# A change to a kernel

A Trainium2 kernel in raw Bass. Each change is traced through the code before it is run; then its result is given, and at the end why.

## The inputs

From the reference program:

~~~python
D_MODEL = 1024
BATCH = 1
SEQ = 256
DEPTH = 2
CHUNK = 64
N_MIXERS = 2
N_GLA_LAYERS = (DEPTH + 1) // 2
N_LRU_LAYERS = DEPTH // 2
EPS = 1e-6
GLA_HEADS = 4
GLA_DK = D_MODEL // 2 // GLA_HEADS
GLA_DV = D_MODEL // GLA_HEADS
GLA_QK = GLA_HEADS * GLA_DK
GLA_VD = GLA_HEADS * GLA_DV
GLA_GATE_RANK = 16
GLA_GATE_TAU = 16.0
GLA_IN = 2 * GLA_QK + 2 * GLA_VD + GLA_GATE_RANK
LRU_WIDTH = D_MODEL
LRU_BLOCKS = 4
LRU_BLOCK_W = LRU_WIDTH // LRU_BLOCKS
CONV_W = 4
LRU_C = 8.0
N_EXPERTS = 16
N_GROUPS = 4
EXPERTS_PER_GROUP = N_EXPERTS // N_GROUPS
TOP_K = 2
D_EXPERT = 512
DEPTH_2 = 1
GRID_W = 64
CTX_LEN = 256
CONV_W_2 = 3
M_HEADS = 4
M_HEAD_DIM = 128
M_WIDTH = M_HEADS * M_HEAD_DIM
M_CHUNK = 64
A_HEADS = 4
A_SUB_DIM = 64
A_V_DIM = 2 * A_SUB_DIM
A_WIDTH = A_HEADS * A_V_DIM
Q_BLOCK = 128
ROPE_BASE = 10000.0
ROPE_FREQS = A_SUB_DIM // 4
S_HEADS = 8
S_HEAD_DIM = 64
S_WIDTH = S_HEADS * S_HEAD_DIM
S_GROUPS = 2
S_STATE = 128
S_CHUNK = 64
D_FF = 2816
N_BRANCH = 3
N_MOD = 6
def setup_inputs(seed=0):
    out = dict(first_inputs(seed))
    for name, value in second_inputs(seed + 1).items():
        if name != "x":
            out[name + "_2"] = value
    return out
def setup_inputs(seed=0):
    import zlib
    import numpy as np
    out = dict(_drawn_inputs(seed))
    spreads = {}
    factors = {'lru_b_r': 8.0,
     'lru_b_i': 8.0,
     'norm1_g_2': 3.977,
     'norm2_g_2': 3.55,
     'm_conv_b_2': 64.0,
     'm_igate_b_2': 48.711,
     'm_norm_g_2': 8.0,
     'a_qnorm_g_2': 8.0,
     'a_knorm_g_2': 8.0,
     'a_lambda_2': 8.0,
     'a_subln_g_2': 8.0,
     's_conv_b_2': 8.0,
     's_d_2': 64.0,
     's_norm_g_2': 6.748}
    for name, (base, spread) in spreads.items():
        noise = np.random.default_rng([zlib.crc32(name.encode()), seed]).standard_normal(out[name].shape)
        drawn = base * np.exp(spread * noise) if base else spread * noise
        out[name] = __import__('jax').numpy.asarray(drawn.astype(out[name].dtype))
    for name, factor in factors.items():
        out[name] = (out[name] * factor).astype(out[name].dtype)
    return out
~~~

## The kernel

This version passes the check below. Parts that the changes do not touch are left out, as marked.

~~~python
import math
from contextlib import ExitStack
import numpy as np
import concourse.bass as bass
from concourse import mybir
F32 = mybir.dt.float32
ALU = mybir.AluOpType
ACT = mybir.ActivationFunctionType
AX = mybir.AxisListType.X
P = 128
D = 1024
KT = D // P
T = 256
TT = T // P
TC = 512
EPS = 1e-6
EXPERTS, GROUPS, D_EXPERT = 16, 4, 512
FT = D_EXPERT // P
GLA_H, GLA_CHUNK, GLA_DV = 4, 64, 256
CHUNKS = T // GLA_CHUNK
M_H, A_H, S_H, SUB = 4, 4, 8, 64
D_FF = 2816
FF_PAIRS = D_FF // 256
LAM_INIT = 0.8 - 0.6 * math.exp(0.0)
U_QK, U_V, U_O, U_G, U_AQ, U_AK, U_AV, U_Z, U_XBC, U_DT, U_MERGE = np.cumsum(
    [0, 1024, 512, 512, 16, 512, 512, 512, 512, 1024, 16]).tolist()
RING = 6
SLOT = 2048
C_ID, C_ONE, C_BLK, C_ROT, C_COS, C_SIN, C_FWD, C_BWD, C_SGN, C_EPS, C_IOTA, C_TRI, C_END = np.cumsum(
# ... lines 30 to 56 left out
VECTORS = [("c", 8), ("c_2", 8), ("c_ctx_2", 8), ("ada_b", 96), ("b_mod_2", 48), ("norm_mix_g", 16),
# ... lines 58 to 62 left out
COL, N_ROWS = {}, 0
# ... lines 64 to 66 left out
ROW_TILES = -(-N_ROWS // P)
class Count:
    def __init__(self):
        self.at = {}
    def __call__(self, sem, by=1):
        self.at[sem.name] = self.at.get(sem.name, 0) + by
        return self.at[sem.name]
    def now(self, sem):
        return self.at.get(sem.name, 0)
class Banks:
    def __init__(self, banks, ready, taken):
        self.banks, self.ready, self.taken, self.n = banks, ready, taken, 0
    def fill(self, pe):
        if self.n >= len(self.banks):
            pe.wait_ge(self.taken, self.n - len(self.banks) + 1)
        return self.banks[self.n % len(self.banks)]
    def read(self, eng):
        eng.wait_ge(self.ready, self.n + 1)
        return self.banks[self.n % len(self.banks)]
    def step(self):
        self.n += 1
def build(nc, A, out):
    f_rows = "(k p) n -> p k n"
    def wide(w, col, kt=KT):
        n = SLOT // kt
        return w[:, col:col + n].rearrange(f_rows, p=P), kt, n
    def tall(w, row):
        return w[row:row + 256, :].rearrange(f_rows, p=P), 2, D
# ... lines 95 to 124 left out
    SLOTS = []
    for what, load in plan():
        SLOTS += [(what, load)] if what != "moe" else [("moe", load)] * (6 * EXPERTS)
    freed = {}
    with ExitStack() as ctx:
        def sb(name, shape):
            return ctx.enter_context(nc.sbuf_tensor(name, shape, F32))
        sems = {}
        def sem(name):
            if name not in sems:
                sems[name] = ctx.enter_context(nc.semaphore(name))
            return sems[name]
        ring = sb("ring", [P, RING, SLOT])
# ... lines 138 to 140 left out
        hh = sb("hh", [P, KT, TC])
        mods = sb("mods", [P, 4, 48])
        gains = sb("gains", [P, 6, KT])
        cond = sb("cond", [P, 24])
        cond_t = sb("cond_t", [P, 24])
        lnt = sb("lnt", [P, TC])
# ... lines 147 to 158 left out
        ROOM = 28200
        work = sb("work", [P, ROOM])
        used = [0, 0]
        def room(*shape):
            n = int(np.prod(shape))
            a = work[:, used[0]:used[0] + n]
            used[0] += n
            assert used[0] <= ROOM, (used, shape)
            if len(shape) == 1:
                return a
            names = "abcd"[:len(shape)]
            return a.rearrange(f"p ({' '.join(names)}) -> p {' '.join(names)}",
                               **{k: v for k, v in zip(names, shape)})
        def again(at=0):
            used[0] = at
        ident, ones = con[:, C_ID:C_ID + P], con[:, C_ONE:C_ONE + P]
# ... lines 175 to 179 left out
        def col(name, j=0, n=1):
            return cols[:, COL[name] + j:COL[name] + j + n]
        banks = [ctx.enter_context(nc.psum_tensor(f"bank{i}", [P, 512], F32))[:, :] for i in range(8)]
        def act_banks():
            return Banks(banks[:4], sem("act_tile_ready"), sem("act_tile_taken"))
        def dve_banks():
            return Banks(banks[4:], sem("dve_tile_ready"), sem("dve_tile_taken"))
# ... lines 187 to 190 left out
        base = used[0]
# ... lines 192 to 195 left out
        again(base)
        e_cb, e_th, e_t1, e_he, e_ct = room(EXPERTS, T), room(2, T), room(T), room(FT, T), room(T)
# ... lines 198 to 201 left out
        side, side_acc, side_raw = room(2, KT, 384), room(9, P), room(EXPERTS + 1, 9)
        again(base)
        mod_acc = room(2, 2, P)
        again(0)
# ... lines 206 to 239 left out
        landed = [sem(f"slot_landed{i}") for i in range(RING)]
# ... lines 241 to 282 left out
        def _(pe):
            c = Count()
            to_act, to_dve = act_banks(), dve_banks()
            slot = [0]
            def weights(what, kt):
                g = slot[0]
                assert SLOTS[g][0] == what, (g, SLOTS[g][0], what)
                pe.wait_ge(landed[g % RING], 16 * (g // RING + 1))
                slot[0] += 1
                return ring[:, g % RING, :].rearrange("p (k n) -> p k n", k=kt)
            def free_slot(sem_, value, back=1):
                freed[slot[0] - back] = (sem_, value)
            def close(banks_, ins):
                ins.then_inc(banks_.ready, 1)
                banks_.step()
            def linear(what, to, rhs, n, kt=KT, tiles=2, width=None):
                w = weights(what, kt)
                for m in range(tiles):
                    ps = to.fill(pe)
                    for k in range(kt):
                        ins = pe.matmul(ps[:, 0:n], w[:, k, m * P:(m + 1) * P], rhs(k), start=k == 0, stop=k == kt - 1)
                    close(to, ins)
                free_slot(to.ready, to.n)
            def by_token(what, to, src, tiles):
                w = weights(what, KT)
                for t in range(tiles):
                    ps = to.fill(pe)
                    for k in range(KT):
                        ins = pe.matmul(ps[:, 0:256], src(k, t), w[:, k, :], start=k == 0, stop=k == KT - 1)
                    close(to, ins)
                free_slot(to.ready, to.n)
            def norm_sum(parts, n, lhs=ones):
                pe.wait_ge(s["norm_sq"], c(s["norm_sq"]))
                ps = to_act.fill(pe)
                for k, part in enumerate(parts):
                    ins = pe.matmul(ps[:, 0:n], lhs, part, start=k == 0, stop=k == len(parts) - 1)
                close(to_act, ins)
# ... lines 320 to 347 left out
            def norm(n=T):
                norm_sum([sq[:, k, 0:n] for k in range(KT)], n)
                pe.wait_ge(s["normed"], c(s["normed"]))
# ... lines 351 to 395 left out
            def side_sums(e):
                pe.wait_ge(sem("side_part"), e + 1)
                pe.wait_ge(sem("hidden_ready"), 4 * e + 3)
                for b in range(3):
                    for i in range(4 * b, min(4 * b + 4, 9)):
                        ins = pe.transpose(banks[b][:, (i - 4 * b) * P:(i - 4 * b + 1) * P], side_acc[:, i, :], ident)
                ins.then_inc(sem("side_turned"), 1)
            def experts(layer):
                norm()
# ... lines 405 to 410 left out
                marks["logits", layer] = to_act.n
                pe.wait_ge(sem("combine"), layer + 1)
                ps = to_dve.fill(pe)
                for t in range(TT):
# ... lines 415 to 427 left out
                for b in range(4):
                    pe.matmul(banks[4 + b][:, :], e_zero[:, 0:P], e_zero[:, :], start=True, stop=False,
                              skip_group_check=True)
                g0, first = slot[0], layer * EXPERTS
                gate_used, gu_ready, down_used = sem("gate_used"), sem("gate_up_ready"), sem("down_used")
                gu_taken, he_ready = sem("gate_up_taken"), sem("hidden_ready")
                def landed_at(j, e):
                    g = g0 + j
                    assert SLOTS[g][0] == "moe"
                    pe.wait_ge(landed[g % RING], 16 * (g // RING + 1) + 16 * e)
                    return ring[:, g % RING, :]
                with pe.Fori(0, EXPERTS) as e:
                    for pair in range(2):
                        for up in range(2):
                            w = landed_at(2 * pair + up, e).rearrange("p (k n) -> p k n", k=KT)
                            for q in range(2):
                                f = 2 * pair + q
                                if not up:
                                    pe.wait_ge(gu_taken, 4 * (e + first) + f + 1)
                                    if layer == 0 and f < 3:
                                        pe.wait_ge(sem("side_read"), 3 * e + f + 1)
                                for k in range(KT):
                                    ins = pe.matmul(banks[f][:, up * T:(up + 1) * T], w[:, k, q * P:(q + 1) * P],
                                                    h(k), start=k == 0, stop=k == KT - 1)
                                if up:
                                    ins.then_inc(gu_ready, 1)
                            if not up:
                                ins.then_inc(gate_used, 1)
                    for pair in range(2):
                        w = landed_at(4 + pair, e).rearrange("p (k n) -> p k n", k=2)
                        for q in range(2):
                            f = 2 * pair + q
                            pe.wait_ge(he_ready, 4 * (e + first) + f + 1)
                            for m in range(KT):
                                ins = pe.matmul(banks[4 + m // 2][:, (m % 2) * T:(m % 2 + 1) * T],
                                                w[:, q, m * P:(m + 1) * P], e_he[:, f, :], start=False, stop=False,
                                                skip_group_check=True)
                        ins.then_inc(down_used, 1)
                        if layer == 0 and pair == 0:
                            side_sums(e)
                if layer == 0:
                    pe.wait_ge(gu_taken, 4 * EXPERTS + 4)
                    pe.wait_ge(sem("side_part"), EXPERTS + 1)
                    pe.wait_ge(sem("side_read"), 3 * EXPERTS + 3)
                    for b in range(3):
                        for i in range(4 * b, min(4 * b + 4, 9)):
                            ins = pe.transpose(banks[b][:, (i - 4 * b) * P:(i - 4 * b + 1) * P], side_acc[:, i, :],
                                               ident)
                    ins.then_inc(sem("side_turned"), 1)
# ... lines 477 to 479 left out
                ins.then_inc(sem("experts_done"), 1)
                slot[0] += 6 * EXPERTS
                last = first + EXPERTS
                for j, (sm, v) in enumerate(((gate_used, 2 * last - 1), (gu_ready, 4 * last - 2),
                                             (gate_used, 2 * last), (gu_ready, 4 * last),
                                             (down_used, 2 * last - 1), (down_used, 2 * last))):
                    freed[slot[0] - 6 + j] = (sm, v)
# ... lines 487 to 539 left out
            pe.wait_ge(sem("m_qk"), 8)
            def products(k_of, q_of):
                for half in range(2):
                    ps = to_dve.fill(pe)
                    for q in range(2):
                        ins = pe.matmul(ps[:, q * T:(q + 1) * T], k_of(2 * half + q), q_of, start=True, stop=True)
                    close(to_dve, ins)
            def spread(to, *rows):
                ps = to.fill(pe)
                for i, (tile, n, r) in enumerate(rows):
                    ins = pe.matmul(ps[:, i * T:(i + 1) * T], ident[0:n, r:r + 1].to_broadcast([n, P]), tile[0:n, :],
                                    start=True, stop=True)
                close(to, ins)
# ... lines 553 to 654 left out
            def down(i, w, g):
                pe.wait_ge(sem("ff_hidden"), 2 * i + 2)
                for q in range(2):
                    for m in range(KT):
                        ins = pe.matmul(banks[4 + m // 2][:, (m % 2) * T:(m % 2 + 1) * T], w[:, q, m * P:(m + 1) * P],
                                        f_he[:, i % 2, q, :], start=False, stop=False, skip_group_check=True)
                ins.then_inc(sem("ff_down_used"), 1)
                freed[g] = (sem("ff_down_used"), i + 1)
# ... lines 663 to 684 left out
        def _(sp):
            def reuse(g):
                if g >= RING:
                    sm, value = freed[g - RING]
                    sp.wait_ge(sm, value)
            def load(g, src, kt, n):
                sp.dma_start(ring[:, g % RING, :].rearrange("p (k n) -> p k n", k=kt), src).then_inc(landed[g % RING], 16)
            def expert(layer, g0, e, j, sl):
                if j < 4:
                    w = A["moe_w_gate"] if j % 2 == 0 else A["moe_w_up"]
                    c0 = 256 * (j // 2)
                    src = w[layer, sl, :, c0:c0 + 256].rearrange("o (k p) n -> p (o k) n", p=P)
                    load(g0 + j, src, KT, 256)
                else:
                    r0 = 256 * (j - 4)
                    src = A["moe_w_down"][layer, sl, r0:r0 + 256, :].rearrange("o (k p) n -> p (o k) n", p=P)
                    load(g0 + j, src, 2, D)
            g = 0
            while g < len(SLOTS):
                what, arg = SLOTS[g]
                if what != "moe":
                    reuse(g)
                    load(g, *arg)
                    g += 1
                    continue
                for j in range(6):
                    reuse(g + j)
                    expert(arg, g, 0, j, slice(0, 1))
                first = arg * EXPERTS
                with sp.Fori(1, EXPERTS) as e:
                    for j, (sm, per, at) in enumerate((("gate_used", 2, 1), ("gate_up_ready", 4, 2),
                                                       ("gate_used", 2, 2), ("gate_up_ready", 4, 4),
                                                       ("down_used", 2, 1), ("down_used", 2, 2))):
                        sp.wait_ge(sem(sm), per * e + (per * (first - 1) + at))
                        expert(arg, g, e, j, bass.ds(e, 1))
                g += 6 * EXPERTS
            for t in range(TT):
                sp.wait_ge(sem("act_tile_taken"), marks["out", t])
                sp.dma_start(out[0, t * P:(t + 1) * P, :], o_tok[:, t, :]).then_inc(sem("stored"), 16)
            sp.wait_ge(sem("stored"), 16 * TT)
        @block.gpsimd
        def _(pool):
            def load(i, cols_):
                w = (ada[1], w_mod)[i]
                pool.dma_start(side[:, i], w[:, cols_].rearrange(f_rows, p=P)).then_inc(sem(f"side_landed{i}"), 16)
            pool.wait_ge(sem("combine"), 1)
            for i in range(2):
                load(i, slice(0, 384))
            with pool.Fori(1, EXPERTS) as e:
                for i in range(2):
                    pool.wait_ge(sem(f"side_used{i}"), e)
                    load(i, bass.ds(e * 384, 384))
        @block.scalar
        def _(act):
            c = Count()
            tiles = act_banks()
            def a(ins, done=s["act_step"]):
                ins.then_inc(done, 1)
                act.wait_ge(done, c(done))
            def take(dst, src=None, func=ACT.Identity, n=T, parts=P, done=None, **kw):
                ps = tiles.read(act)
                view = ps[0:parts, 0:n] if src is None else src(ps)
                act.activation(dst, view, func, **kw).then_inc(tiles.taken, 1)
                tiles.step()
                if done is not None:
                    act.wait_ge(tiles.taken, tiles.n)
            inv_n = [0]
            def inverse(count, n=T, at=0):
                ps = tiles.read(act)
                ins = act.activation(lnt[:, 0:n], ps[:, 0:n], ACT.Ln, bias=eps, scale=1.0 / count)
                ins.then_inc(tiles.taken, 1)
                tiles.step()
                act.wait_ge(tiles.taken, tiles.n)
                a(act.activation(inv[:, inv_n[0] % 4, at:at + n], lnt[:, 0:n], ACT.Exp, scale=-0.5), s["norm_inv"])
                inv_n[0] += 1
            for dst, src in early:
                act.dma_start(dst, src).then_inc(sem("conditions"), 16)
            for dst, src in loads:
                act.dma_start(dst, src, allow_slow_non_contiguous=True).then_inc(s["params"], 16)
            act.wait_ge(sem("cleared"), 1)
            for dst, src in later:
                act.dma_start(dst, src, allow_slow_non_contiguous=True).then_inc(s["params"], 16)
            act.wait_ge(sem("dve_tile_taken"), 1)
            a(act.activation(cond_t[:, :], cols[:, 0:24], ACT.Tanh, scale=0.5), sem("cond_tanh"))
# ... lines 769 to 789 left out
            def experts(layer):
                inverse(D)
                take(r_s, n=32, func=ACT.Tanh, scale=0.5, done=True)
                first = layer * EXPERTS
                with act.Fori(0, EXPERTS) as e:
                    for f in range(FT):
                        act.wait_ge(sem("gate_up_ready"), 4 * (e + first) + f + 1)
                        act.wait_ge(sem("gate_up_taken"), 4 * (e + first) + f + 3)
                        act.activation(e_th[:, f % 2, :], banks[f][:, 0:T], ACT.Tanh, scale=0.5)\
                            .then_inc(sem("gate_tanh"), 1)
# ... lines 800 to 837 left out
            def slot_of(dsts, **kw):
                return lambda: [take(dst, **kw) for dst in dsts]
# ... lines 840 to 916 left out
        def _(dve):
            c = Count()
            tiles = dve_banks()
            def v(ins, done=s["dve_step"]):
                ins.then_inc(done, 1)
                dve.wait_ge(done, c(done))
            def tt(o, i0, i1, op, done=s["dve_step"]):
                v(dve.tensor_tensor(o, i0, i1, op), done)
            def ts(o, i0, s1, s2, op0, op1=None, done=s["dve_step"]):
                if op1 is None:
                    v(dve.tensor_scalar(o, i0, s1, None, op0), done)
                else:
                    v(dve.tensor_scalar(o, i0, s1, s2, op0, op1), done)
            def stt(o, i0, sc, i1, op0, op1, done=s["dve_step"]):
                v(dve.scalar_tensor_tensor(out=o, in0=i0, scalar=sc, in1=i1, op0=op0, op1=op1), done)
            def take():
                return tiles.read(dve)
            def took(ins):
                ins.then_inc(tiles.taken, 1)
                tiles.step()
                dve.wait_ge(tiles.taken, tiles.n)
            inv_n = [0]
            def inverse():
                dve.wait_ge(s["norm_inv"], inv_n[0] + 1)
                i = inv[:, inv_n[0] % 4, :]
                inv_n[0] += 1
                return i
# ... lines 944 to 959 left out
            def mod_sum(j):
                ps = take()
                took(dve.tensor_reduce(mods[:, 0, 2 * j:2 * j + 2], ps[:, 0:256].rearrange("p (m q) -> p m q", m=2),
                                       AX, add))
            for j in range(24):
                assert SLOTS[j][0] == "mod"
                dve.wait_ge(landed[j % RING], 16 * (j // RING + 1))
                w = ring[:, j % RING, :].rearrange("p (k n) -> p k n", k=KT)
                acc = mod_acc[:, j % 2].rearrange("p m q -> p (m q)")
# ... lines 969 to 976 left out
            def all_gains(which):
                for i, (layer, at, g) in enumerate(
                        ((0, 8, col("norm_mix_g", 0, 8)), (0, 32, col("norm_ffn_g", 0, 8)),
                         (1, 8, col("norm_mix_g", 8, 8)), (1, 32, col("norm_ffn_g", 8, 8)),
                         (2, 8, col("norm1_g_2", 0, 8)), (2, 32, col("norm2_g_2", 0, 8)))):
                    if (layer == 0) == (which == 0):
                        stt(gains[:, i, :], mods[:, layer, at:at + 8], 1.0, g, add, mul)
            all_gains(0)
            def norm(gain, shift, sq_=None, src=x, at=T):
                q = sq if sq_ is None else sq_
                tt(q[:, :, 0:T], src[:, :, 0:T], src[:, :, 0:T], mul, done=s["norm_sq"])
                i = inverse()
                for k in range(KT):
                    stt(hh[:, k, at:at + T], src[:, k, 0:T], gain[:, k:k + 1], i[:, 0:T], mul, mul)
                    ts(hh[:, k, at:at + T], hh[:, k, at:at + T], shift[:, k:k + 1], None, add,
                       done=s["normed"] if k == KT - 1 else s["dve_step"])
            def residual(gate):
                for k in range(KT):
                    ps = take()
                    took(dve.scalar_tensor_tensor(out=x[:, k, :], in0=ps[:, 0:T], scalar=gate[:, k:k + 1],
                                                  in1=x[:, k, :], op0=mul, op1=add))
# ... lines 998 to 1049 left out
            def side_read(e):
                one_more = e + 1
                dve.wait_ge(sem("side_turned"), one_more)
                for b in range(3):
                    n = (4, 4, 1)[b]
                    src = banks[b][:, 0:n * P].rearrange("p (m q) -> p m q", m=n)
                    if isinstance(e, int):
                        dst = side_raw[:, e, 4 * b:4 * b + n]
                    else:
                        dst = side_raw[:, bass.ds(e, 1), 4 * b:4 * b + n].rearrange("p o m -> p (o m)")
                    dve.tensor_reduce(dst, src, AX, add).then_inc(sem("side_read"), 1)
            def side_products(e):
                accs = [side_acc[:, 3 * i:3 * i + 3, :].rearrange("p m q -> p (m q)") for i in range(3)]
                for i in range(2):
                    dve.wait_ge(sem(f"side_landed{i}"), 16 * (e + 1))
                    for k in range(KT):
                        w = side[:, i, k, :]
                        for q in ((0,) if i == 0 else (1, 2)):
                            cnd = cond[:, 8 * q + k:8 * q + k + 1]
                            if k == 0:
                                ins = dve.tensor_scalar(accs[q], w, cnd, None, mul)
                            else:
                                dve.wait_ge(sem(f"side_step{q}"), (KT - 1) * e + k)
                                ins = dve.scalar_tensor_tensor(out=accs[q], in0=w, scalar=cnd, in1=accs[q], op0=mul,
                                                               op1=add)
                            if k < KT - 1:
                                ins.then_inc(sem(f"side_step{q}"), 1)
                            elif q == 1:
                                ins.then_inc(sem("side_first"), 1)
                            elif q == 0:
                                ins.then_inc(sem("side_used0"), 1)
                            else:
                                ins.then_inc(sem("side_used1"), 1)
                dve.wait_ge(sem("side_first"), e + 1)
                dve.wait_ge(sem("side_used0"), e + 1)
                dve.wait_ge(sem("side_used1"), e + 1)
                dve.sem_inc(sem("side_part"), 1)
            def experts(layer):
                norm(gains[:, 2 * layer + 1, :], mods[:, layer, 24:32])
                v(dve.memset(e_zero, 0.0))
                dve.wait_ge(sem("act_tile_taken"), marks["logits", layer])
# ... lines 1091 to 1128 left out
                if layer == 0:
                    v(dve.memset(side_acc, 0.0), sem("side_part"))
                    for f in range(3):
                        dve.sem_inc(sem("side_read"), 1)
                if layer == 0:
                    for f in range(FT):
                        dve.sem_inc(sem("gate_up_taken"), 1)
                with dve.Fori(0, EXPERTS) as e:
                    n = 4 * (e + first)
                    for f in range(FT):
                        dve.wait_ge(sem("gate_tanh"), n + (f + 1))
                        dve.scalar_tensor_tensor(out=e_t1, in0=e_th[:, f % 2, :], scalar=1.0, in1=banks[f][:, 0:T],
                                                 op0=add, op1=mul).then_inc(sem("silu2"), 1)
                        dve.wait_ge(sem("silu2"), n + (f + 1))
                        dve.scalar_tensor_tensor(out=e_t1, in0=e_t1, scalar=0.5, in1=banks[f][:, T:TC], op0=mul,
                                                 op1=mul).then_inc(sem("gate_up_taken"), 1)
                        dve.wait_ge(sem("gate_up_taken"), n + (f + 5))
                        dve.tensor_tensor(e_he[:, f, :], e_t1, e_cb[:, bass.ds(e, 1), :].rearrange("p o t -> p (o t)"),
                                          mul).then_inc(sem("hidden_ready"), 1)
                        dve.wait_ge(sem("hidden_ready"), n + (f + 1))
                    if layer == 0:
                        side_read(e)
                        side_products(e)
                if layer == 0:
                    side_read(EXPERTS)
                    dve.wait_ge(sem("side_read"), 3 * EXPERTS + 6)
                    raw = side_raw[:, 1:, :]
# ... lines 1156 to 1160 left out
                    stt(misc[:, 48:56], mods[:, 3, 8:16], 1.0, col("norm1_g_2", 0, 8), add, mul)
                dve.wait_ge(sem("experts_done"), layer + 1)
                for k in range(KT):
                    stt(x[:, k, :], banks[4 + k // 2][:, (k % 2) * T:(k % 2 + 1) * T],
# ... lines 1165 to 1240 left out
            ts(z_e, z_sp, decay[:, 1:2], None, mul)
            def turn(dst, src, parts):
                for q in range(parts):
                    r = slice(32 * q, 32 * q + 32)
                    if q % 2 == 0:
                        v(dve.tensor_copy(dst[r, :], src[r, :]))
                    else:
                        v(dve.tensor_copy(dst[r, 0:T], src[r, 0:T][:, ::-1]))
                        v(dve.tensor_copy(dst[r, T:TC], src[r, T:TC][:, ::-1]))
# ... lines 1250 to 1277 left out
            def conv3(dst, pad, w, b, j, lat_only, done):
                if lat_only:
                    d_, p_ = dst[:, j, T:TC], lambda tap: pad[:, j, 1, tap:tap + T]
                else:
                    d_ = dst[:, j, :].rearrange("p (s t) -> p s t", s=2)
                    p_ = lambda tap: pad[:, j, :, tap:tap + T]
                ts(d_, p_(0), col(w, j), col(b, j), mul, add)
                stt(d_, p_(1), col(w, 8 + j), d_, mul, add)
                stt(d_, p_(2), col(w, 16 + j), d_, mul, add, done=done)
# ... lines 1287 to 1452 left out
_INS = ['x', 'c', 'gla_w_in', 'gla_w_gate_up', 'gla_b_gate', 'gla_norm_g', 'gla_w_out', 'lru_w_in', 'lru_conv_w',
# ... lines 1454 to 1459 left out
def kernel(**inputs):
# ... lines 1461 to 1467 left out
    for name in _INS + ["consts"]:
        a = _np.ascontiguousarray(inputs[name])
        arrays[f"in_{name}_dram"] = a
        args[name] = nc.dram_tensor(f"in_{name}_dram", a.shape, _mybir.dt.from_np(a.dtype), kind="ExternalInput").ap()
    out = nc.dram_tensor("out_0_dram", (1, T, D), F32, kind="ExternalOutput").ap()
# ... lines 1473 to 1476 left out
~~~

## The check

Each version is built for the chip and then run in the instruction-level simulator with its race detector on. The run must end, and the outputs must be finite and agree with the reference within bounds. A version can fail by a data race, a semaphore race, a deadlock, NaN or inf, wrong values, a read of memory that it has not written, or a refusal by the build. The simulator fills memory that was never written with NaN and refuses most reads of bytes that still belong to an earlier tile.

## Change 1, to the kernel above

~~~diff
--- before.py
+++ after.py
@@ -4,6 +4,7 @@
 import concourse.bass as bass
 from concourse import mybir
 F32 = mybir.dt.float32
+F32R = mybir.dt.float32r
 ALU = mybir.AluOpType
 ACT = mybir.ActivationFunctionType
 AX = mybir.AxisListType.X
@@ -24,6 +25,7 @@
 LAM_INIT = 0.8 - 0.6 * math.exp(0.0)
 U_QK, U_V, U_O, U_G, U_AQ, U_AK, U_AV, U_Z, U_XBC, U_DT, U_MERGE = np.cumsum(
     [0, 1024, 512, 512, 16, 512, 512, 512, 512, 1024, 16]).tolist()
+PASSES = ((0, 0), (0, 1), (1, 0))
 RING = 6
 SLOT = 2048
 C_ID, C_ONE, C_BLK, C_ROT, C_COS, C_SIN, C_FWD, C_BWD, C_SGN, C_EPS, C_IOTA, C_TRI, C_END = np.cumsum(
@@ -157,6 +159,11 @@
         d_skip = sb("d_skip", [P, 4])
         misc = sb("misc", [P, 64])
         ROOM = 28200
+        PARTS = (2 * KT + 2 * FT) * T + 4 * SLOT
+        with nc.sbuf_tensor("parts", [P, PARTS], F32R) as parts:
+            h_parts = parts[:, 0:2 * KT * T].rearrange("p (o k t) -> p o k t", o=2, k=KT)
+            he_parts = parts[:, 2 * KT * T:(2 * KT + 2 * FT) * T].rearrange("p (o f t) -> p o f t", o=2, f=FT)
+            w_parts = parts[:, PARTS - 4 * SLOT:PARTS].rearrange("p (b o n) -> p b o n", b=2, o=2)
         work = sb("work", [P, ROOM])
         used = [0, 0]
         def room(*shape):
@@ -193,8 +200,8 @@
         g_z, g_l, g_kt, g_lr = room(4, T), room(4, T), room(TT, 512), room(T)
         g_s, g_o = room(CHUNKS, GLA_H, GLA_DV), room(8, T)
         g_gam = room(4, CHUNKS)
-        again(base)
-        e_cb, e_th, e_t1, e_he, e_ct = room(EXPERTS, T), room(2, T), room(T), room(FT, T), room(T)
+        again(PARTS)
+        e_cb, e_th, e_t1, e_ct = room(EXPERTS, T), room(2, T), room(T), room(T)
         e_zero = room(512)
         r_s, r_sel, r_pair, r_gs, r_gm, r_key, r_km, r_oh = (room(32), room(32), room(8, 6), room(8), room(2), room(8),
                                                              room(2), room(8))
@@ -428,18 +435,18 @@
                 for b in range(4):
                     pe.matmul(banks[4 + b][:, :], e_zero[:, 0:P], e_zero[:, :], start=True, stop=False,
                               skip_group_check=True)
+                pe.wait_ge(sem("h_split"), layer + 1)
                 g0, first = slot[0], layer * EXPERTS
                 gate_used, gu_ready, down_used = sem("gate_used"), sem("gate_up_ready"), sem("down_used")
                 gu_taken, he_ready = sem("gate_up_taken"), sem("hidden_ready")
-                def landed_at(j, e):
-                    g = g0 + j
-                    assert SLOTS[g][0] == "moe"
-                    pe.wait_ge(landed[g % RING], 16 * (g // RING + 1) + 16 * e)
-                    return ring[:, g % RING, :]
+                def split_at(j, e, kt):
+                    assert SLOTS[g0 + j][0] == "moe"
+                    pe.wait_ge(sem("low_ready"), 6 * (e + first) + j + 1)
+                    return [w_parts[:, j % 2, o].rearrange("p (k n) -> p k n", k=kt) for o in range(2)]
                 with pe.Fori(0, EXPERTS) as e:
                     for pair in range(2):
                         for up in range(2):
-                            w = landed_at(2 * pair + up, e).rearrange("p (k n) -> p k n", k=KT)
+                            w = split_at(2 * pair + up, e, KT)
                             for q in range(2):
                                 f = 2 * pair + q
                                 if not up:
@@ -447,21 +454,24 @@
                                     if layer == 0 and f < 3:
                                         pe.wait_ge(sem("side_read"), 3 * e + f + 1)
                                 for k in range(KT):
-                                    ins = pe.matmul(banks[f][:, up * T:(up + 1) * T], w[:, k, q * P:(q + 1) * P],
-                                                    h(k), start=k == 0, stop=k == KT - 1)
+                                    for i, (a_, b_) in enumerate(PASSES):
+                                        ins = pe.matmul(banks[f][:, up * T:(up + 1) * T],
+                                                        w[a_][:, k, q * P:(q + 1) * P], h_parts[:, b_, k, :],
+                                                        start=k == 0 and i == 0, stop=k == KT - 1 and i == 2)
                                 if up:
                                     ins.then_inc(gu_ready, 1)
                             if not up:
                                 ins.then_inc(gate_used, 1)
                     for pair in range(2):
-                        w = landed_at(4 + pair, e).rearrange("p (k n) -> p k n", k=2)
+                        w = split_at(4 + pair, e, 2)
                         for q in range(2):
                             f = 2 * pair + q
                             pe.wait_ge(he_ready, 4 * (e + first) + f + 1)
                             for m in range(KT):
-                                ins = pe.matmul(banks[4 + m // 2][:, (m % 2) * T:(m % 2 + 1) * T],
-                                                w[:, q, m * P:(m + 1) * P], e_he[:, f, :], start=False, stop=False,
-                                                skip_group_check=True)
+                                for a_, b_ in PASSES:
+                                    ins = pe.matmul(banks[4 + m // 2][:, (m % 2) * T:(m % 2 + 1) * T],
+                                                    w[a_][:, q, m * P:(m + 1) * P], he_parts[:, b_, f, :],
+                                                    start=False, stop=False, skip_group_check=True)
                         ins.then_inc(down_used, 1)
                         if layer == 0 and pair == 0:
                             side_sums(e)
@@ -479,11 +489,8 @@
                                     skip_group_check=True)
                 ins.then_inc(sem("experts_done"), 1)
                 slot[0] += 6 * EXPERTS
-                last = first + EXPERTS
-                for j, (sm, v) in enumerate(((gate_used, 2 * last - 1), (gu_ready, 4 * last - 2),
-                                             (gate_used, 2 * last), (gu_ready, 4 * last),
-                                             (down_used, 2 * last - 1), (down_used, 2 * last))):
-                    freed[slot[0] - 6 + j] = (sm, v)
+                for j in range(6):
+                    freed[slot[0] - 6 + j] = (sem("low_ready"), 6 * (first + EXPERTS - 1) + j + 1)
             experts(0)
             norm()
             for j in range(8):
@@ -712,10 +719,8 @@
                     expert(arg, g, 0, j, slice(0, 1))
                 first = arg * EXPERTS
                 with sp.Fori(1, EXPERTS) as e:
-                    for j, (sm, per, at) in enumerate((("gate_used", 2, 1), ("gate_up_ready", 4, 2),
-                                                       ("gate_used", 2, 2), ("gate_up_ready", 4, 4),
-                                                       ("down_used", 2, 1), ("down_used", 2, 2))):
-                        sp.wait_ge(sem(sm), per * e + (per * (first - 1) + at))
+                    for j in range(6):
+                        sp.wait_ge(sem("low_ready"), 6 * e + (6 * (first - 1) + j + 1))
                         expert(arg, g, e, j, bass.ds(e, 1))
                 g += 6 * EXPERTS
             for t in range(TT):
@@ -727,13 +732,38 @@
             def load(i, cols_):
                 w = (ada[1], w_mod)[i]
                 pool.dma_start(side[:, i], w[:, cols_].rearrange(f_rows, p=P)).then_inc(sem(f"side_landed{i}"), 16)
+            def products(i, n):
+                if i == 0:
+                    pool.wait_ge(sem("side_turned"), n)
+                pool.wait_ge(sem(f"side_landed{i}"), 16 * n)
+                for k in range(KT):
+                    w = side[:, i, k, :]
+                    for q in ((0,) if i == 0 else (1, 2)):
+                        cnd, acc = cond[:, 8 * q + k:8 * q + k + 1], side_acc[:, 3 * q:3 * q + 3, :]
+                        acc = acc.rearrange("p m q -> p (m q)")
+                        if k:
+                            pool.wait_ge(sem(f"side_step{q}"), (KT - 1) * n + (k - KT + 1))
+                        if k == 0:
+                            ins = pool.tensor_scalar(acc, w, cnd, None, ALU.mult)
+                        else:
+                            ins = pool.scalar_tensor_tensor(out=acc, in0=w, scalar=cnd, in1=acc, op0=ALU.mult,
+                                                            op1=ALU.add)
+                        done = sem(f"side_step{q}") if k < KT - 1 else sem(f"side_used{q}")
+                        ins.then_inc(done, 1)
+                for q in ((0,) if i == 0 else (1, 2)):
+                    pool.wait_ge(sem(f"side_used{q}"), n)
+                if i:
+                    pool.sem_inc(sem("side_part"), 1)
             pool.wait_ge(sem("combine"), 1)
             for i in range(2):
                 load(i, slice(0, 384))
+            pool.wait_ge(sem("side_part"), 1)
             with pool.Fori(1, EXPERTS) as e:
                 for i in range(2):
-                    pool.wait_ge(sem(f"side_used{i}"), e)
+                    products(i, e)
                     load(i, bass.ds(e * 384, 384))
+            for i in range(2):
+                products(i, EXPERTS)
         @block.scalar
         def _(act):
             c = Count()
@@ -791,12 +821,31 @@
                 inverse(D)
                 take(r_s, n=32, func=ACT.Tanh, scale=0.5, done=True)
                 first = layer * EXPERTS
+                g0 = [i for i, sl in enumerate(SLOTS) if sl[0] == "moe"][layer * 6 * EXPERTS]
+                gate_used, gu_ready, down_used = sem("gate_used"), sem("gate_up_ready"), sem("down_used")
+                def high(j, e):
+                    g = g0 + j
+                    act.wait_ge(landed[g % RING], 16 * (g // RING + 1) + 16 * e)
+                    n = e + first
+                    if j == 0:
+                        act.wait_ge(down_used, 2 * n + 1)
+                    elif j == 1:
+                        act.wait_ge(down_used, 2 * n + 2)
+                    elif j % 2 == 0:
+                        act.wait_ge(gate_used, 2 * n + j // 2)
+                    else:
+                        act.wait_ge(gu_ready, 4 * n + j - 1)
+                    act.activation(w_parts[:, j % 2, 0, :], ring[:, g % RING, :], ACT.Identity)\
+                        .then_inc(sem("high_ready"), 1)
                 with act.Fori(0, EXPERTS) as e:
-                    for f in range(FT):
-                        act.wait_ge(sem("gate_up_ready"), 4 * (e + first) + f + 1)
-                        act.wait_ge(sem("gate_up_taken"), 4 * (e + first) + f + 3)
-                        act.activation(e_th[:, f % 2, :], banks[f][:, 0:T], ACT.Tanh, scale=0.5)\
-                            .then_inc(sem("gate_tanh"), 1)
+                    for j in range(6):
+                        if j in (3, 5):
+                            for f in (j - 3, j - 2):
+                                act.wait_ge(gu_ready, 4 * (e + first) + f + 1)
+                                act.wait_ge(sem("gate_up_taken"), 4 * (e + first) + f + 3)
+                                act.activation(e_th[:, f % 2, :], banks[f][:, 0:T], ACT.Tanh, scale=0.5)\
+                                    .then_inc(sem("gate_tanh"), 1)
+                        high(j, e)
             experts(0)
             inverse(D)
             for j in range(8):
@@ -1058,35 +1107,11 @@
                     else:
                         dst = side_raw[:, bass.ds(e, 1), 4 * b:4 * b + n].rearrange("p o m -> p (o m)")
                     dve.tensor_reduce(dst, src, AX, add).then_inc(sem("side_read"), 1)
-            def side_products(e):
-                accs = [side_acc[:, 3 * i:3 * i + 3, :].rearrange("p m q -> p (m q)") for i in range(3)]
-                for i in range(2):
-                    dve.wait_ge(sem(f"side_landed{i}"), 16 * (e + 1))
-                    for k in range(KT):
-                        w = side[:, i, k, :]
-                        for q in ((0,) if i == 0 else (1, 2)):
-                            cnd = cond[:, 8 * q + k:8 * q + k + 1]
-                            if k == 0:
-                                ins = dve.tensor_scalar(accs[q], w, cnd, None, mul)
-                            else:
-                                dve.wait_ge(sem(f"side_step{q}"), (KT - 1) * e + k)
-                                ins = dve.scalar_tensor_tensor(out=accs[q], in0=w, scalar=cnd, in1=accs[q], op0=mul,
-                                                               op1=add)
-                            if k < KT - 1:
-                                ins.then_inc(sem(f"side_step{q}"), 1)
-                            elif q == 1:
-                                ins.then_inc(sem("side_first"), 1)
-                            elif q == 0:
-                                ins.then_inc(sem("side_used0"), 1)
-                            else:
-                                ins.then_inc(sem("side_used1"), 1)
-                dve.wait_ge(sem("side_first"), e + 1)
-                dve.wait_ge(sem("side_used0"), e + 1)
-                dve.wait_ge(sem("side_used1"), e + 1)
-                dve.sem_inc(sem("side_part"), 1)
             def experts(layer):
                 norm(gains[:, 2 * layer + 1, :], mods[:, layer, 24:32])
                 v(dve.memset(e_zero, 0.0))
+                v(dve.tensor_copy(h_parts[:, 0], hh[:, :, T:TC]))
+                tt(h_parts[:, 1], hh[:, :, T:TC], h_parts[:, 0].bitcast(F32), sub, done=sem("h_split"))
                 dve.wait_ge(sem("act_tile_taken"), marks["logits", layer])
                 ts(r_s, r_s, 1.0, 0.5, add, mul)
                 grp = r_sel.rearrange("p (g i) -> p g i", i=4)
@@ -1133,22 +1158,38 @@
                 if layer == 0:
                     for f in range(FT):
                         dve.sem_inc(sem("gate_up_taken"), 1)
+                    for _ in range(2):
+                        dve.sem_inc(sem("down_used"), 1)
+                def low(j, e):
+                    dve.wait_ge(sem("high_ready"), 6 * (e + first) + j + 1)
+                    dve.tensor_tensor(w_parts[:, j % 2, 1, :], ring[:, (g0 + j) % RING, :],
+                                      w_parts[:, j % 2, 0, :].bitcast(F32), sub).then_inc(sem("low_ready"), 1)
+                def hidden(f, e):
+                    n = 4 * (e + first)
+                    dve.wait_ge(sem("gate_tanh"), n + (f + 1))
+                    dve.scalar_tensor_tensor(out=e_t1, in0=e_th[:, f % 2, :], scalar=1.0, in1=banks[f][:, 0:T],
+                                             op0=add, op1=mul).then_inc(sem("silu2"), 1)
+                    dve.wait_ge(sem("silu2"), n + (f + 1))
+                    dve.scalar_tensor_tensor(out=e_t1, in0=e_t1, scalar=0.5, in1=banks[f][:, T:TC], op0=mul,
+                                             op1=mul).then_inc(sem("gate_up_taken"), 1)
+                    dve.wait_ge(sem("gate_up_taken"), n + (f + 5))
+                    dve.tensor_tensor(e_t1, e_t1, e_cb[:, bass.ds(e, 1), :].rearrange("p o t -> p (o t)"),
+                                      mul).then_inc(sem("hidden_whole"), 1)
+                    dve.wait_ge(sem("hidden_whole"), n + (f + 1))
+                    dve.tensor_copy(he_parts[:, 0, f, :], e_t1).then_inc(sem("hidden_high"), 1)
+                    dve.wait_ge(sem("hidden_high"), n + (f + 1))
+                    dve.tensor_tensor(he_parts[:, 1, f, :], e_t1, he_parts[:, 0, f, :].bitcast(F32),
+                                      sub).then_inc(sem("hidden_ready"), 1)
+                    dve.wait_ge(sem("hidden_ready"), n + (f + 1))
+                g0 = [i for i, sl in enumerate(SLOTS) if sl[0] == "moe"][layer * 6 * EXPERTS]
                 with dve.Fori(0, EXPERTS) as e:
-                    n = 4 * (e + first)
-                    for f in range(FT):
-                        dve.wait_ge(sem("gate_tanh"), n + (f + 1))
-                        dve.scalar_tensor_tensor(out=e_t1, in0=e_th[:, f % 2, :], scalar=1.0, in1=banks[f][:, 0:T],
-                                                 op0=add, op1=mul).then_inc(sem("silu2"), 1)
-                        dve.wait_ge(sem("silu2"), n + (f + 1))
-                        dve.scalar_tensor_tensor(out=e_t1, in0=e_t1, scalar=0.5, in1=banks[f][:, T:TC], op0=mul,
-                                                 op1=mul).then_inc(sem("gate_up_taken"), 1)
-                        dve.wait_ge(sem("gate_up_taken"), n + (f + 5))
-                        dve.tensor_tensor(e_he[:, f, :], e_t1, e_cb[:, bass.ds(e, 1), :].rearrange("p o t -> p (o t)"),
-                                          mul).then_inc(sem("hidden_ready"), 1)
-                        dve.wait_ge(sem("hidden_ready"), n + (f + 1))
+                    for j in range(6):
+                        if j in (3, 5):
+                            for f in (j - 3, j - 2):
+                                hidden(f, e)
+                        low(j, e)
                     if layer == 0:
                         side_read(e)
-                        side_products(e)
                 if layer == 0:
                     side_read(EXPERTS)
                     dve.wait_ge(sem("side_read"), 3 * EXPERTS + 6)
~~~

### Trace

1. The hunks in order.
- Header: adds `F32R` and `PASSES`.
- Allocation: `parts` [128, 14336] F32R is opened and closed before `work`; it gives `h_parts`, `he_parts` and `w_parts`.
- Rooms: the expert rooms start at `again(PARTS)`; `e_he` goes.
- PE experts: waits `h_split` and `low_ready`, three passes per product, operands from parts; `freed` uses `low_ready`.
- SP: reloads wait on `low_ready`.
- Pool: takes over the side products, with `side_step*`, `side_used0..2`, `side_part`.
- ACT: `high(j, e)` writes `w_parts[:, j % 2, 0]`, incs `high_ready`, interleaved with the tanh.
- DVE: drops `side_products`; adds the `h_parts` split, `low`, `hidden`, and two starting incs of `down_used`.

2. Space. PARTS = (16 + 8) * 256 + 4 * 2048 = 14336 words. Then `e_cb` 4096, `e_th` 512, `e_t1` 256, `e_ct` 256 give 19456; `e_zero` 512 gives 19968; the router rooms 32+32+48+8+2+8+2+8 = 140 give 20108. `side` 6144, `side_acc` 1152, `side_raw` 153 end at 27557 words, 110228 bytes, against 112800. One left-out line may add up to 643 words. `parts` is closed before `work` opens, so it costs nothing extra provided its bytes are handed to `work`; the rooms from word 14336 are laid out for that, and do not meet it.

3. What lies under the parts? `again(PARTS)` replaces `again(base)`, so words below `base` are now overwritten too. The rooms below `base` are in left-out lines. If `sq` is there, PE reads it in `norm_sum`, ACT's `inverse` follows, and DVE passes `inverse()` before writing `h_parts`, so that case is ordered. Any other resident of those words cannot be judged from the print.

4. Operands. Both matmul operands are F32R slices of `parts`, and output is fp32 PSUM. Every F32R byte PE reads is written through an F32R view: `h_parts[:, 0]` by `tensor_copy`, `h_parts[:, 1]` by `tt`, the weights by `activation` and `tensor_tensor`, the hidden halves by `hidden`. The subtrahend is read back by `bitcast(F32)`, so the low part is the true remainder. `PASSES` indexes (weight, data): high-high, high-low, low-high; only low-low is lost. `sub` is bound in unseen lines, if anywhere. Pool's operands `side`, `cond`, `side_acc` are all SBUF, so the PSUM ban of the Trainium skill's GPSIMD page is not touched. That page does not say whether `scalar_tensor_tensor` exists there.

5. Accumulation flags. Gate: `start` only at k=0, i=0, `stop` at k=7, i=2. The up half starts in the same bank after the gate half is complete, so the bits it clears belong to no open group (the Trainium skill's PSUM page: a start clears the bank's bits, not data). Down products keep `start=False` over banks 4 to 7, opened by the `e_zero` matmuls.

6. Weight buffers, with n = e + first. Buffer 0 serves j = 0, 2, 4; buffer 1 serves 1, 3, 5.
- j=0 waits `down_used` 2n+1. With the two starting incs, the previous expert's j=4 raises it to 2 + 2(n-1) + 1 = 2n+1. It matches.
- j=1 waits 2n+2: the previous j=5. It matches.
- j=2 waits `gate_used` 2n+1: this expert's j=0.
- j=3 waits `gate_up_ready` 4n+2: the j=1 products of f=0,1.
- j=4 waits `gate_used` 2n+2; j=5 waits 4n+4.

Layer 1, n=16: j=0 wants 33, and the total after layer 0 is 2 + 32 = 34. At n=31, j=5 wants 128. `low(j)` waits `high_ready` 6n+j+1, so it inherits the same release before it writes half 1. DVE's read of half 0 ends before `low_ready`, which PE waits for, so the next `high` on that buffer follows it.

7. Can `down_used` be met by the wrong increment? DVE adds 2 before its loop. PE's first inc comes after `low_ready` 5, thus after ACT passed its waits for 1 and 2. The increments are ordered.

8. In layer 1 the wait for 33 is stale, so does ACT overwrite LRU data in `work`? Before `high(0)`, ACT runs `inverse(D)` and `take(r_s, ...)`. The logits come from PE after `norm()`, which waits `normed`, so DVE has left the mixer and its norm. That closes it for `w_parts`.

9. Ring. SP reloads slot j for expert e after `low_ready` 6(e+first-1)+j+1; e=1, first=0, j=0 gives 1. `low` reads the slot last, after ACT's `high`, so both readers are done. For the slots that follow a layer, `freed` gives 6(first+15)+j+1: 91..96, then 187..192. ACT waits `landed` at 16*(g//6+1)+16e, the values PE used before.

10. Order of work across engines. ACT: high 0,1,2, tanh 0,1, high 3,4, tanh 2,3, high 5. DVE: low 0,1,2, hidden 0,1, low 3,4, hidden 2,3, low 5, side read. PE: j=0..5. Tanh 0 needs j=1 on PE, which needs low 1: before hidden 0 on DVE. High 3 needs `gate_up_ready` 4n+2, already there. High 4 needs PE j=2, which needs low 2 and the previous expert's `side_read`. Tanh 2 needs j=3, which needs low 3, issued before hidden 2. j=5 needs low 5, after hidden 3, which nothing in j=5 must precede. No cycle shows.

11. `side_sums(e)` needs `hidden_ready` 4e+3: hidden 2 needs gu_ready for f=2, from j=3, which PE has issued before j=4. DVE's `side_read(e)` then gets `side_turned` e+1. Next expert's gate waits `side_read` 3e+f+1 over the starting 3 increments. Satisfied.

12. Hidden buffers. `he_parts[:, :, f]` of expert e is written after `gate_tanh`, after `gate_up_ready` of e. PE matmuls complete in program order (the Trainium skill's TensorE page), so the down products of e-1 are over. `e_t1` is rewritten in place, each step waited: `silu2`, `gate_up_taken` n+f+5, `hidden_whole`, `hidden_high`, `hidden_ready`.

13. Pool. For n=1, `side_turned` 1 follows PE's turning of the zeroed `side_acc`; `side_landed0` 16; steps wait 7n+k-7, so k=1 waits 1 and k=7 waits 7. For n=2, k=1 waits 8: correct, as seven incs come per trip. For n=16, k=7 waits 112. `side_used1` and `side_used2` are both waited before `load(1, ...)`, so the DMA overwrites nothing being read. `side_part` becomes 1 + n; PE's last wait of 17 is met by `products(1, 16)`. DVE's inc comes before Pool's by `pool.wait_ge(sem("side_part"), 1)`. `side_acc` is rewritten only after `side_turned` n. `cond` is complete before `combine`, as far as the order on DVE shows. Each Q7 core touches its own partitions only.

14. Removed waits: `side_first` has no remaining waiter in the print, and the waits for landed data in the old DVE products reappear on Pool. `h_split` is 1 then 2, matching `layer + 1`, after which PE reads `h_parts`.

15. Weighing. All printed counts, buffers and orders agree. The riskiest new access is ACT's write to `w_parts[:, j % 2, 0, :]`, closed by the `down_used`, `gate_used` and `gu_ready` waits of `high`. What remains is unseen: the rooms below `base`, and build acceptance of the Pool operation and the F32R alias. The forecast is a pass.

Verdict before the run: it passes the check (chance of passing: 77 in 100).

### Result

The version was refused by the build.

~~~text
ValueError: I-4217: Engine Pool is invalid for TensorScalarPtr instruction. Must be DVE. A scalar_tensor_tensor runs only on the Vector engine (DVE), and the compiler refuses the program. Use nc.vector.scalar_tensor_tensor
  line 1514, in kernel: build(nc, args, out)
  line 730, in build: @block.gpsimd
  line 763, in _: products(i, e)
  line 749, in products: ins = pool.scalar_tensor_tensor(out=acc, in0=w, scalar=cnd, in1=acc, op0=ALU.mult,
~~~

## Trying a fix

The build refuses `pool.scalar_tensor_tensor` in `products(0, e)`: the message says that this instruction runs only on DVE. Change 1 moved the side products from DVE to `@block.gpsimd` and kept the fused multiply and add for k = 1 to 7. The k = 0 `pool.tensor_scalar` call, made earlier with the same scalar `cnd`, was not what the message named. Step 15 left acceptance of the Pool operation open. The repair must keep the products on Pool, as a scaling followed by a `tensor_tensor` add, and needs 384 words for the product. `side` supplies them: q = 0 and q = 2 are the last readers of `w`, so they scale it in place, while q = 1 may use the spent block k - 1. Two completions per k make 1 + 6 * 2 + 1 = 14 increments of `side_step` per trip. No other printed Pool line uses the fused form.

~~~diff
--- before.py
+++ after.py
@@ -739,14 +739,17 @@
                 for k in range(KT):
                     w = side[:, i, k, :]
+                    if k:
+                        for q in ((0,) if i == 0 else (1, 2)):
+                            pool.wait_ge(sem(f"side_step{q}"), 2 * (KT - 1) * n + (2 * (k - KT + 1) - 1))
                     for q in ((0,) if i == 0 else (1, 2)):
                         cnd, acc = cond[:, 8 * q + k:8 * q + k + 1], side_acc[:, 3 * q:3 * q + 3, :]
                         acc = acc.rearrange("p m q -> p (m q)")
-                        if k:
-                            pool.wait_ge(sem(f"side_step{q}"), (KT - 1) * n + (k - KT + 1))
                         if k == 0:
                             ins = pool.tensor_scalar(acc, w, cnd, None, ALU.mult)
                         else:
-                            ins = pool.scalar_tensor_tensor(out=acc, in0=w, scalar=cnd, in1=acc, op0=ALU.mult,
-                                                            op1=ALU.add)
+                            part = side[:, i, k - 1, :] if q == 1 else w
+                            pool.tensor_scalar(part, w, cnd, None, ALU.mult).then_inc(sem(f"side_step{q}"), 1)
+                            pool.wait_ge(sem(f"side_step{q}"), 2 * (KT - 1) * n + 2 * (k - KT + 1))
+                            ins = pool.tensor_tensor(acc, acc, part, ALU.add)
                         done = sem(f"side_step{q}") if k < KT - 1 else sem(f"side_used{q}")
                         ins.then_inc(done, 1)
~~~

Pool now issues only `tensor_scalar` and `tensor_tensor`. For n = 1 the waits are 1 and 2 at k = 1, and 13 and 14 at k = 7; each later trip adds 14. Both step waits precede the q = 1 write to block k - 1, so q = 2 has finished with it, and the `side_used` waits still precede the reload. No room or semaphore is added. The remaining risks are later build checks of Pool operands, the F32R alias and the unseen rooms. Chance of passing: 70 in 100.

The patched version passed the check.

The run confirms that the refusal is gone and that the version meets the check; it was not run on a chip. The patch cures the fault and keeps the side products on Pool. It gives up the fused operation and the freedom of q = 1 to start a k before q = 2 has ended the last. "Pool now issues only" is false: `pool.dma_start` and `pool.sem_inc` remain. Returning the fused form to `dve` would have undone that move.

## Why change 1 failed

The rule comes from the message: "A scalar_tensor_tensor runs only on the Vector engine (DVE)". The refusal goes by the engine that issues this instruction, and operands in SBUF do not lift it. In the passing kernel the same operation stood in DVE's `side_products` as `dve.scalar_tensor_tensor`, and its engine protected it.

On a chip. The build refuses this version, so no program exists and nothing reaches a chip.

The trace in hindsight. Step 4 reached the deciding line and left open whether Pool may issue `scalar_tensor_tensor`. It tested only whether the operands lie in SBUF, then moved on. Step 15 listed the same doubt as a remainder and still forecast a pass.

The diff itself gave the warning: it deletes `dve.scalar_tensor_tensor` and adds `pool.scalar_tensor_tensor`, while every other printed use is on `dve`. That made acceptance of the Pool operation a greater risk than the ACT write that step 15 chose.

The recounted numbers hold: 27557 words without the line that step 2 could not see, `down_used` 33 against 34, and the Pool waits of 8 and 112 in the failing version. In the patched version those two waits become 15 and 223. Its pass bears out the orders of steps 6 to 12 as the check sees them, and the doubts about the F32R alias and the rooms below `base` did not come true there.

To carry over. When a change moves a compute instruction from the Vector engine to GpSimd, check that this very instruction is allowed on GpSimd, besides checking where its operands lie. By the message, `scalar_tensor_tensor` is not.
